# A change to a kernel

A Trainium2 kernel in raw Bass. Each change is traced through the code before it is run; then its result is given, and at the end why.

## The inputs

From the reference program:

~~~python
D_MODEL = 1024
BATCH = 1
SEQ = 256
DEPTH = 1
N_META = 16
GDN_HEADS = 8
GDN_DK = 128
GDN_DV = 128
CONV_WIDTH = 4
CHUNK = 64
ATT_HEADS = 8
ATT_KV_HEADS = 2
ATT_HD = 128
ATT_GROUP = ATT_HEADS // ATT_KV_HEADS
IDX_HEADS = 8
IDX_HD = 64
TOPK_MAX = 256
Q_BLOCK = 128
ROPE_THETA = 10000.0
D_FF = 4 * D_MODEL
EPS = 1e-6
GDN_QK_W = GDN_HEADS * GDN_DK
GDN_V_W = GDN_HEADS * GDN_DV
ATT_Q_W = ATT_HEADS * ATT_HD
ATT_KV_W = ATT_KV_HEADS * ATT_HD
SPLITS = (GDN_QK_W, GDN_QK_W, GDN_V_W, GDN_V_W, GDN_HEADS, GDN_HEADS,
          ATT_Q_W, ATT_KV_W, ATT_KV_W, IDX_HEADS * IDX_HD, IDX_HD, IDX_HEADS,
          D_MODEL, D_MODEL)
N_IN = sum(SPLITS)
DEPTH_2 = 2
HEAD_DIM = 64
MIX_HEADS = 12
MIX_WIDTH = MIX_HEADS * HEAD_DIM
MEM_HEADS = 4
MEM_WIDTH = MEM_HEADS * HEAD_DIM
MEM_LEN = 256
CONV_WIDTH_2 = 3
ROPE_DIM = HEAD_DIM // 4
ROPE_THETA_2 = 500000.0
MOBA_BLOCK = 256
MOBA_TOPK = 3
MOBA_Q_CHUNK = 16
D_FF_2 = 2816
N_EXPERTS = 8
TOP_K = 2
LN_EPS = 1e-5
def setup_inputs(seed=0):
    out = dict(first_inputs(seed))
    for name, value in second_inputs(seed + 1).items():
        if name != "x":
            out[name + "_2"] = value
    return out
def setup_inputs(seed=0):
    import zlib
    import numpy as np
    out = dict(_drawn_inputs(seed))
    spreads = {}
    factors = {'post_mlp_norm': 2.806}
    for name, (base, spread) in spreads.items():
        noise = np.random.default_rng([zlib.crc32(name.encode()), seed]).standard_normal(out[name].shape)
        drawn = base * np.exp(spread * noise) if base else spread * noise
        out[name] = jnp.asarray(drawn.astype(out[name].dtype))
    for name, factor in factors.items():
        out[name] = (out[name] * factor).astype(out[name].dtype)
    return out
~~~

## The kernel

This version passes the check below. Parts that the changes do not touch are left out, as marked.

~~~python
from contextlib import ExitStack
import numpy as np
import concourse.bass as bass
from concourse import mybir
F32 = mybir.dt.float32
I32 = mybir.dt.int32
U32 = mybir.dt.uint32
ALU = mybir.AluOpType
ACT = mybir.ActivationFunctionType
AX = mybir.AxisListType.X
P = 128
NM = 16
SEQ = 256
T = NM + SEQ
NSLOT = 4
NEG = -1e30
TAKEN = -3e38
C_IN = dict(gq=0, gk=1024, gv=2048, gz=3072, gb=4096, ga=4104, aq=4112, ak=5136, av=5392,
            iq=5648, ik=6160, iw=6224, gate_a=6232, gate_b=7256)
def shape_constants():
    i = np.arange(P)
    s, c = i[:, None], i[None, :]
    f = np.float32
    out = {}
    out["ident"] = (s == c).astype(f)
    out["ones"] = np.ones((P, P), f)
    out["U"] = (s <= c).astype(f)
    out["Us"] = (s < c).astype(f)
# ... lines 29 to 32 left out
    for b in (1, 2, 4, 8, 16, 32, 64):
        out[f"m{b}"] = ((s // (2 * b) == c // (2 * b)) & (c % (2 * b) >= b) & (s % (2 * b) < b)).astype(f)
    for name, hd, half in (("R128", 128, 64), ("R64", 64, 32), ("R16", 64, 8)):
        r = np.zeros((P, P), f)
        for m in range(P):
            if m % hd < half:
                r[m + half, m] = -1
            elif m % hd < 2 * half:
                r[m - half, m] = 1
        out[name] = r
    out["hmask"] = (s // 16 == np.arange(8)[None, :]).astype(f)
    out["Rep"] = ((s == c % 16) & (s < 16)).astype(f)
    out["CB"] = np.concatenate([np.zeros((P, P), f), np.where(c <= s, 0, NEG).astype(f)], 1)
    pos = np.arange(T, dtype=f)
    for name, dim in (("A", 128), ("I", 64)):
        inv = f(10000.0) ** (-np.arange(0, dim, 2, dtype=f) / f(dim))
        ang = pos[None, :] * inv.astype(f)[i % (dim // 2)][:, None]
        out["cos" + name] = np.cos(ang).astype(f)
        out["sin" + name] = np.sin(ang).astype(f)
    inv2 = f(500000.0) ** (-np.arange(0, 16, 2, dtype=f) / f(16))
    out["inv2"] = np.where(i % 64 < 16, inv2[i % 8], 0).astype(f)[:, None]
    out["iota8"] = np.tile(np.arange(8, dtype=f), (P, 1))
    return out
def layout():
    off, n = {}, 0
    for k, v in shape_constants().items():
        off[k] = (n, v.shape[1])
        n += v.shape[1]
    return off, n
class Queue:
    def __init__(self, name, sem):
        self.name, self.sem, self.ops, self.n, self.seen = name, sem, [], 0, {}
    def wait(self, *tokens):
        for t in tokens:
            if t is None:
                continue
            if isinstance(t, list):
                self.wait(*t)
                continue
            sem, val = t
            if self.seen.get(id(sem), 0) < val:
                self.seen[id(sem)] = val
                self.ops.append(lambda e, sem=sem, val=val: e.wait_ge(sem, val))
    def __call__(self, fn, *tokens):
        self.wait(*tokens)
        self.n += 1
        self.ops.append(lambda e, fn=fn: fn(e).then_inc(self.sem, 1))
        return (self.sem, self.n)
    def quiet(self, fn, *tokens):
        self.wait(*tokens)
        self.ops.append(fn)
    def last(self):
        return (self.sem, self.n) if self.n else None
    def play(self, e):
        for op in self.ops:
            op(e)
class Pool:
    def __init__(self, bufs):
        self.bufs, self.free, self.i = bufs, [[] for _ in bufs], 0
    def take(self):
        i = self.i
        self.i = (i + 1) % len(self.bufs)
        return i, self.bufs[i], self.free[i]
    def give(self, i, *tokens):
        self.free[i] = list(tokens)
def program(nc, A, cst, out, dbg=None):
    ctx = ExitStack()
    with ctx:
        def sb(name, shape, dt=F32):
            return ctx.enter_context(nc.sbuf_tensor(name, shape, dt))
        def sem(name):
            return ctx.enter_context(nc.semaphore(name))
        off, ncst = layout()
        ring = sb("ring", [P, NSLOT, 4096])
        C = sb("consts", [P, ncst])
        hT = sb("hT", [P, 8, T])
        nT = sb("nT", [P, 8, T])
        vec = sb("vec", [P, 224])
        sm = sb("sm", [P, 512])
        ARN = 27600
        arena = sb("arena", [P, ARN])
        bank = [ctx.enter_context(nc.psum_tensor(f"bank{i}", [P, 512], F32)) for i in range(8)]
        def cc(name, a=0, b=None):
            o, n = off[name]
            return C[:, o + a:o + (n if b is None else b)]
        PE = Queue("PE", sem("s_pe"))
        V = Queue("V", sem("s_dve"))
        S = Queue("S", sem("s_act"))
        G = Queue("G", sem("s_pool"))
        SP = Queue("SP", None)
        s_slot = [sem(f"s_slot{i}") for i in range(NSLOT)]
        n_slot = [0] * NSLOT
        s_in = [sem(f"s_in{i}") for i in range(8)]
        n_in = [0] * 8
        s_out = sem("s_out")
        PS = Pool([b[:, :] for b in bank])
        W = Pool([ring[:, i, :] for i in range(NSLOT)])
        top = [0]
        def carve(*dims):
            n = int(np.prod(dims))
            a = arena[:, top[0]:top[0] + n]
            top[0] += n
            assert top[0] <= ARN, top[0]
            if len(dims) == 2:
                a = a.rearrange("p (a b) -> p a b", a=dims[0])
            elif len(dims) == 3:
                a = a.rearrange("p (a b c) -> p a b c", a=dims[0], b=dims[1])
            return a
        smtop = [0]
        def small(n):
            a = sm[:, smtop[0]:smtop[0] + n]
            smtop[0] += n
            assert smtop[0] <= 512
            return a
        def everyone():
            return [q.last() for q in (PE, V, S, G)]
        def load_in(which, dst, src, *tokens):
            n_in[which] += 16
            SP.quiet(lambda e: e.dma_start(dst, src).then_inc(s_in[which], 16), *tokens)
            return (s_in[which], n_in[which])
        def stream(parts, shape):
            i, buf, free = W.take()
            k, n = shape
            view = buf[:, 0:k * n].rearrange("p (k n) -> p k n", k=k)
            for pick, src in parts:
                n_slot[i] += 16
                SP.quiet(lambda e, d=pick(view), s=src, i=i: e.dma_start(d, s).then_inc(s_slot[i], 16), *free)
            return i, view, (s_slot[i], n_slot[i])
        def lin(w, K, c0, ncols, rhs, n, t_rhs, evac):
            KT = K // P
            for g0 in range(0, ncols, 512):
                gw = min(512, ncols - g0)
                banks = {}
                for kb in range(0, KT, 8):
                    nk = min(8, KT - kb)
                    src = w[kb * P:(kb + nk) * P, c0 + g0:c0 + g0 + gw].rearrange("(k p) n -> p k n", p=P)
                    slot, view, tw = stream([(lambda v: v, src)], (nk, gw))
                    for mi in range(gw // P):
                        if kb == 0:
                            banks[mi] = PS.take()
                        bi, ps, free = banks[mi]
                        PE.wait(tw, t_rhs, free)
                        for k in range(nk):
                            kk = kb + k
                            f = lambda e, ps=ps, view=view, k=k, mi=mi, kk=kk, r=rhs(kk): e.matmul(
                                ps[:, 0:n], view[:, k, mi * P:(mi + 1) * P], r,
                                start=(kk == 0), stop=(kk == KT - 1))
                            if k == nk - 1:
                                t = PE(f)
                            else:
                                PE.quiet(f)
                        if kb + nk == KT:
                            PS.give(bi, evac(g0 // P + mi, ps[:, 0:n], t))
                    W.give(slot, t)
        def lin_tok(view, ncols, lhs, nk, t_w, t_lhs, m):
            bi, ps, free = PS.take()
            PE.wait(t_w, t_lhs, free)
            for k in range(nk):
                f = lambda e, ps=ps, k=k, a=lhs(k), b=view(k): e.matmul(ps[0:m, 0:ncols], a, b, start=(k == 0), stop=(k == nk - 1))
                if k == nk - 1:
                    t = PE(f)
                else:
                    PE.quiet(f)
            return bi, ps[0:m, 0:ncols], t
        def mm1(ps, lhsT, rhs, *tokens, start=True, stop=True):
            return PE(lambda e, ps=ps: e.matmul(ps, lhsT, rhs, start=start, stop=stop), *tokens)
        ident = cc("ident")
        ones = cc("ones")
        wsm = carve(8, 24)
        top_g = top[0]
        xin = carve(2, 1024)
        min_ = carve(1024)[0:NM, :]
# ... lines 205 to 229 left out
        posi = sb("posi", [P, SEQ], I32)
        t_pos = load_in(4, posi[:, :], A["positions_2"].to_broadcast([P, SEQ]))
# ... lines 232 to 243 left out
        def vcol(name, i):
            return vec[:, vrows[name] + i:vrows[name] + i + 1]
# ... lines 246 to 259 left out
        def inv_rms(sq, K, n, scale, eps, dst, t_sq):
            bi, ps, free = PS.take()
            PE.wait(t_sq, t_c, free)
            for k in range(K):
                f = lambda e, ps=ps, k=k, b=sq(k): e.matmul(ps[:, 0:n], ones, b, start=(k == 0), stop=(k == K - 1))
                if k == K - 1:
                    t = PE(f)
                else:
                    PE.quiet(f)
            t1 = S(lambda e, ps=ps: e.activation(dst, ps[:, 0:n], ACT.Sqrt, bias=eps, scale=scale), t, t_eps)
            PS.give(bi, t1)
            return V(lambda e: e.reciprocal(dst, dst), t1)
        def rms_scaled(src, n, gname, gi, dst, add, t_src):
            m = top[0]
            sq = carve(8, n)
# ... lines 275 to 291 left out
        top[0] = top_g
# ... lines 293 to 299 left out
        XP, SQ, RR = Pool(xpads), Pool(sqs), Pool(rs_)
# ... lines 301 to 331 left out
            def evac(j, ps, t):
                xi, xp, xfree = XP.take()
                t1 = S(lambda e, ps=ps: e.copy(xp[:, 3:3 + T], ps), t, xfree, t_z)
                d = dst[:, j, :]
                tv = V(lambda e: e.tensor_scalar(d, xp[:, 0:T], vcol("conv_w", w0 + j), None, ALU.mult), t1, t_vec, t_in_done)
                for u in range(1, 4):
                    tv = V(lambda e, u=u: e.scalar_tensor_tensor(out=d, in0=xp[:, u:u + T], scalar=vcol("conv_w", 24 * u + w0 + j), in1=d, op0=ALU.mult, op1=ALU.add), tv)
                XP.give(xi, tv)
                t2 = S(lambda e: e.activation(d, d, ACT.Silu), tv)
                done.append(t2)
                return t1
# ... lines 343 to 362 left out
        top[0] = mark_gdn
        g0 = everyone()
        dec = carve(17, P)
        AT = carve(17, P)
        D = carve(17, P)
        DT = carve(17, P)
# ... lines 369 to 384 left out
        t2 = V(lambda e: e.tensor_copy(gB[:, 0:16].rearrange("p (h c) -> p c h", c=2), b3[:, 0:16].rearrange("p (c h) -> p c h", c=2)), t_iw)
        t3 = V(lambda e: e.tensor_copy(gmb[:, 0:8], g3[:, 16:24]), t_g3)
        t4 = V(lambda e: e.tensor_copy(gmb[:, 8:16], b3[:, 16:24]), t_iw)
        bi, ps, free = PS.take()
# ... lines 389 to 394 left out
        bi, ps, free = PS.take()
# ... lines 396 to 399 left out
        t1 = V(lambda e, ps=ps: e.tensor_copy(GC, ps[:, 0:17]), t)
        t2 = V(lambda e, ps=ps: e.tensor_copy(GL, ps[:, 17:34]), t)
        PS.give(bi, t1, t2)
        t3 = V(lambda e: e.tensor_tensor(ekt, GL, GC, ALU.subtract), t2)
        ta = S(lambda e: e.activation(ekt, ekt, ACT.Exp), t3)
        tb = S(lambda e: e.activation(eg, GC, ACT.Exp), t1)
# ... lines 406 to 409 left out
        def tok(x, m):
            if m == 16:
                return kmeta if x is gk else vmeta
            return x[:, m // 2, NM + P * (m % 2):NM + P * (m % 2) + P]
        def bc(ap, n):
            return ap.unsqueeze(1).to_broadcast([P, n, P])
# ... lines 416 to 484 left out
        MTs.free = [list(EGs.free[0]), list(EGs.free[1]), []]
# ... lines 486 to 529 left out
        TT = DT
        t_T = [t_D[g[0]][1] for g in groups]
        t_kvs = [t for v in t_kv.values() for t in v]
        bi, ps, free = PS.take()
# ... lines 534 to 599 left out
        def evac_z(j, ps, t):
            t = S(lambda e, ps=ps: e.activation(gz[:, j, :], ps, ACT.Silu), t, g1)
            t_zz.append(t)
            return t
# ... lines 604 to 613 left out
        if dbg is not None and "yg" in dbg:
            SP.quiet(lambda e: e.dma_start(dbg["yg"], yg[:, :, 0:SEQ]).then_inc(s_out, 16), t_y)
        def rope(dst, src, rot, cosn, sinn, t_src, guard, tmp, scale=None):
            n = src.shape[-1]
            bi, ps, free = PS.take()
# ... lines 619 to 630 left out
        top[0] = mark_gdn
# ... lines 632 to 645 left out
        def roped(dst, names, rot, scale, n0):
            res = []
            t_r[id(dst)] = res
            def evac(j, ps, t):
                d = dst[:, j, :]
                t = S(lambda e, ps=ps: e.copy(d, ps), t, g2)
                res.append((d, t))
                return t
            return evac, res
        ev, raw_iq = roped(iq, None, None, None, None)
        lin(win, 1024, C_IN["iq"], 512, lambda k: nT[:, k, NM:T], SEQ, t_n, ev)
        slot, view, tw = stream([(lambda v: v[:, :, 0:64], win[:, C_IN["ik"]:C_IN["ik"] + 64].rearrange("(k p) n -> p k n", p=P)),
                                 (lambda v: v[:, :, 64:128], win[:, C_IN["ik"]:C_IN["ik"] + 64].rearrange("(k p) n -> p k n", p=P))], (8, P))
        bi, ps, t = lin_tok(lambda k: nT[:, k, :], T, lambda k: view[:, k, :], 8, tw, t_n, P)
# ... lines 660 to 664 left out
        slot, view, tw = stream([(lambda v: v, win[:, C_IN["ak"]:C_IN["ak"] + 512].rearrange("(k p) n -> p k n", p=P))], (8, 512))
# ... lines 666 to 680 left out
        t_acc = []
# ... lines 682 to 714 left out
        def attention(units, segs, guard):
# ... lines 716 to 771 left out
            def s3(i):
# ... lines 773 to 777 left out
                bi, ps, free = obank["b"]
                PE.wait(free, ts)
                for x, (j, a, n) in enumerate(use):
                    t = mm1(ps[p0:p0 + hd, qt * P:(qt + 1) * P], u["v"](j)[0:n, :], pt[0:n, j, :], start=(x == 0), stop=(x == len(use) - 1))
# ... lines 782 to 786 left out
            N = len(items)
# ... lines 788 to 794 left out
            return res
        units = [dict(q=aq[:, h, :], k=ak[:, h // 4, :], v=lambda j, h=h: av[:, j, (h // 4) * P:(h // 4 + 1) * P],
                      bias=lambda qt: mb[:, qt, 0:NM + P * (qt + 1)], nk=lambda qt: NM + P * (qt + 1),
                      hd=P, p0=0, out=yd[:, h, :], t=[t_aq[h], t_ak[h // 4], t_mb, t_av]) for h in range(8)]
        t_yd = attention(units, [(0, NM), (NM, P), (NM + P, P)], g2)
        if dbg is not None and "yd" in dbg:
            SP.quiet(lambda e: e.dma_start(dbg["yd"], yd).then_inc(s_out, 16), t_yd)
        top[0] = m_att
        g3_ = everyone()
        gate = carve(16, SEQ)
        mg = aq
        t_gate = []
        def evac_gate(j0):
            def evac(j, ps, t):
                t = S(lambda e, ps=ps: e.activation(gate[:, j0 + j, :], ps, ACT.Sigmoid), t, g3_)
                t_gate.append(t)
                return t
            return evac
        lin(win, 1024, C_IN["gate_a"], 1024, lambda k: nT[:, k, NM:T], SEQ, t_n, evac_gate(0))
        lin(win, 1024, C_IN["gate_b"], 1024, lambda k: nT[:, k, NM:T], SEQ, t_n, evac_gate(8))
        t_mg = [None] * 8
        def evac_a(j, ps, t):
            t_mg[j] = V(lambda e, ps=ps: e.tensor_tensor(mg[:, j, :], ps, gate[:, j, :], ALU.mult), t, t_gate, g3_)
            return t_mg[j]
        def evac_b(j, ps, t):
            t1 = V(lambda e, ps=ps: e.tensor_tensor(gate[:, 8 + j, :], ps, gate[:, 8 + j, :], ALU.mult), t, t_gate)
            t_mg[j] = G(lambda e: e.tensor_tensor(mg[:, j, :], mg[:, j, :], gate[:, 8 + j, :], ALU.add), t1, t_mg[j])
            return t1
        lin(A["w_branch_gdn"][0], 1024, 0, 1024, lambda k: yg[:, k, 0:SEQ], SEQ, t_y, evac_a)
        lin(A["w_branch_dsa"][0], 1024, 0, 1024, lambda k: yd[:, k, :], SEQ, t_yd, evac_b)
        def keep(dst, ts, guard):
            def evac(j, ps, t):
                if j % 2:
                    t = V(lambda e, ps=ps: e.tensor_copy(dst[:, j, :], ps), t, guard)
                else:
                    t = S(lambda e, ps=ps: e.copy(dst[:, j, :], ps), t, guard)
                ts.append(t)
                return t
            return evac
        mix, t_mix = yg, []
        lin(A["w_out"][0], 1024, 0, 1024, lambda k: mg[:, k, :], SEQ, list(t_mg), keep(gv[:, :, 0:SEQ], t_mix, g3_))
        top[0] = 0
        x2 = carve(8, SEQ)
        n2 = nT[:, :, 0:SEQ]
        top[0] = m_att
        t_x2 = rms_scaled(gv[:, :, 0:SEQ], SEQ, "post_mix_norm", 0, x2, hT[:, :, NM:T], t_mix)
        top[0] = m_att
        t_n2 = rms_scaled(x2, SEQ, "pre_mlp_norm", 0, n2, None, t_x2)
        g4 = everyone()
        top[0] = top_in
        u_ = carve(32, SEQ)
        t_u = []
        def evac_u(j, ps, t):
            t1 = S(lambda e, ps=ps: e.activation(u_[:, j, :], ps, ACT.Relu), t, g4)
            t_u.append(G(lambda e: e.tensor_tensor(u_[:, j, :], u_[:, j, :], u_[:, j, :], ALU.mult), t1))
            return t1
        lin(A["w_up"][0], 1024, 0, 4096, lambda k: n2[:, k, :], SEQ, t_n2, evac_u)
        dn, t_dn = carve(8, SEQ), []
        lin(A["w_down"][0], 4096, 0, 1024, lambda k: u_[:, k, :], SEQ, t_u, keep(dn, t_dn, g4))
        t_x3 = rms_scaled(dn, SEQ, "post_mlp_norm", 0, x2, x2, t_dn)
        if dbg is not None and "x3" in dbg:
            SP.quiet(lambda e: e.dma_start(dbg["x3"], x2).then_inc(s_out, 16), t_x3)
        g5 = everyone()
        top[0] = top_in
        memT = carve(8, SEQ)
        xm = carve(8, SEQ)
        mix2 = carve(8, SEQ)
        qm = carve(2, SEQ)
        km = carve(2, SEQ)
        vm = carve(2, 256)
        kx = carve(6, SEQ)
        vx = carve(2, 768)
        qx = carve(6, SEQ)
        cos2, sin2 = carve(SEQ), carve(SEQ)
        rtmp2 = Pool([carve(SEQ) for _ in range(3)])
        m_b2 = top[0]
        memin = carve(2, 1024)
        t_mem = load_in(6, memin, A["mem_2"][0].rearrange("(a p) d -> p a d", p=P), g5)
        t_memT = []
        for k in range(8):
            bi, ps, free = PS.take()
            PE.wait(t_mem, free)
            for a in range(2):
                t = PE(lambda e, ps=ps, a=a, k=k: e.transpose(ps[:, a * P:(a + 1) * P], memin[:, a, k * P:(k + 1) * P], ident))
            t = S(lambda e, ps=ps, k=k: e.copy(memT[:, k, :], ps[:, 0:SEQ]), t, g5)
            PS.give(bi, t)
            t_memT.append(t)
        ang, kf = carve(SEQ), carve(SEQ)
        ki = posi
        two_pi = 2 * np.pi
        t = V(lambda e: e.tensor_copy(ang, posi[:, :]), t_pos, g5)
        t = V(lambda e: e.tensor_scalar(ang, ang, cc("inv2"), None, ALU.mult), t)
        for big in (4096.0, 1.0):
            rest = two_pi * big
            parts = []
            for bits in (8, 8):
                sc = 2.0 ** (bits - 1 - np.floor(np.log2(rest)))
                p_ = float(np.floor(rest * sc) / sc)
                parts.append(p_)
                rest -= p_
            parts += [float(np.float32(rest))]
            t = V(lambda e, big=big: e.tensor_scalar(kf, ang, float(1.0 / (two_pi * big)), None, ALU.mult), t)
            t = V(lambda e: e.tensor_copy(ki[:, :], kf), t)
            t = V(lambda e: e.tensor_copy(kf, ki[:, :]), t)
            for p_ in parts:
                t = V(lambda e, p_=p_: e.scalar_tensor_tensor(out=ang, in0=kf, scalar=-p_, in1=ang, op0=ALU.mult, op1=ALU.add), t)
        for cmp_, sgn in ((ALU.is_gt, -two_pi), (ALU.is_lt, two_pi)):
            lim = float(np.pi) if sgn < 0 else -float(np.pi)
            t = V(lambda e, cmp_=cmp_, lim=lim, sgn=sgn: e.tensor_scalar(kf, ang, lim, float(sgn), cmp_, ALU.mult), t)
            t = V(lambda e: e.tensor_tensor(ang, ang, kf, ALU.add), t)
        t = V(lambda e: e.tensor_scalar(ang, ang, 3.1415925, -3.1415925, ALU.min, ALU.max), t)
        t_s2 = S(lambda e: e.activation(sin2, ang, ACT.Sin), t)
        t = S(lambda e: e.activation(kf, ang, ACT.Sin, scale=0.5), t)
        t = V(lambda e: e.tensor_tensor(kf, kf, kf, ALU.mult), t)
        t_rot = [t_s2, V(lambda e: e.tensor_scalar(cos2, kf, -2.0, 1.0, ALU.mult, ALU.add), t)]
        top[0] = m_b2
        alpha = float(4 ** 0.25)
        xcur, t_xc = x2, t_x3
        def mem_kv(layer):
            w = A["w_mem_kv_2"][layer]
            slot, view, tw = stream([(lambda v: v, w.rearrange("(k p) n -> p k n", p=P))], (8, 512))
            tk, tv = [], []
            for j in range(2):
                bi, ps, t = lin_tok(lambda k: memT[:, k, :], SEQ, lambda k, j=j: view[:, k, j * P:(j + 1) * P], 8, tw, t_memT, P)
                t = S(lambda e, ps=ps, j=j: e.copy(km[:, j, :], ps), t, g_l)
                PS.give(bi, t)
                tk.append(t)
            for c in range(2):
                bi, ps, t = lin_tok(lambda k: view[:, k, 256:512], 256, lambda k, c=c: memT[:, k, c * P:(c + 1) * P], 8, tw, t_memT, P)
                t2 = V(lambda e, ps=ps, c=c: e.tensor_copy(vm[:, c, :], ps), t, g_l)
                PS.give(bi, t2)
                tv.append(t2)
            W.give(slot, t)
            return tk + tv
        def layer_norm(src, gname, bname, li, dst, t_src):
            m = top[0]
            mu, r, sq = carve(SEQ), carve(SEQ), carve(8, SEQ)
# ... lines 932 to 948 left out
            return res
        def add_alpha(base, dst, ts, guard):
            def evac(j, ps, t):
                t = V(lambda e, ps=ps: e.scalar_tensor_tensor(out=dst[:, j, :], in0=base[:, j, :], scalar=alpha, in1=ps, op0=ALU.mult, op1=ALU.add), t, guard)
                ts.append(t)
                return t
            return evac
        def memory_units(t_q):
            return [dict(q=qm[64 * (h % 2):64 * (h % 2) + 64, h // 2, :], k=km[64 * (h % 2):64 * (h % 2) + 64, h // 2, :],
                         v=lambda j, h=h: vm[:, j, 64 * h:64 * h + 64], bias=None, nk=lambda qt: SEQ, hd=64, p0=64 * (h % 2),
                         out=mix2[64 * (h % 2):64 * (h % 2) + 64, 6 + h // 2, :], t=t_q) for h in range(4)]
        segs2 = [(0, P), (P, P)]
        def scaled(dst, ts, guard, j0=0):
            def evac(j, ps, t):
                t = S(lambda e, ps=ps: e.activation(dst[:, j - j0, :], ps, ACT.Copy, scale=0.125), t, guard)
                ts.append(t)
                return t
            return evac
        for layer in range(2):
            g_l = everyone()
            t_mkv = mem_kv(layer)
            if layer == 0:
# ... lines 971 to 976 left out
                def evac_h(j, ps, t):
                    t = V(lambda e, ps=ps: e.tensor_tensor(zp[:, j, 2:2 + SEQ], ps, uc[:, j, :], ALU.mult), t, tc_[j], g_l)
                    tz = V(lambda e: e.tensor_scalar(uc[:, j, :], zp[:, j, 0:SEQ], vcol("conv_a_2", j), None, ALU.mult), t, t_zp)
                    for u in (1, 2):
                        tz = V(lambda e, u=u: e.scalar_tensor_tensor(out=uc[:, j, :], in0=zp[:, j, u:u + SEQ], scalar=vcol("conv_a_2", 6 * u + j), in1=uc[:, j, :], op0=ALU.mult, op1=ALU.add), tz)
                    tz_.append(tz)
                    return t
                lin(wa, 1024, 1536, 768, lambda k: xcur[:, k, :], SEQ, t_xc, evac_h)
                def evac_bb(j, ps, t):
                    t = V(lambda e, ps=ps: e.tensor_tensor(mix2[:, j, :], ps, uc[:, j, :], ALU.mult), t, tz_[j], g_l)
                    tm_.append(t)
                    return t
                t_qm = []
                lin(wa, 1024, 2304, 256, lambda k: xcur[:, k, :], SEQ, t_xc, scaled(qm, t_qm, g_l))
                lin(wa, 1024, 0, 768, lambda k: xcur[:, k, :], SEQ, t_xc, evac_bb)
                t_mix2 = tm_ + attention(memory_units(t_qm + t_mkv), segs2, g_l)
            else:
                raw = []
                t_qm = []
                wq = A["w_q_b_2"][0]
                lin(wq, 1024, 0, 768, lambda k: xcur[:, k, :], SEQ, t_xc, keep(qx, raw, g_l))
                lin(wq, 1024, 768, 256, lambda k: xcur[:, k, :], SEQ, t_xc, scaled(qm, t_qm, g_l))
                t_qx = [rope(qx[:, j, :], qx[:, j, :], cc("R16"), cos2, sin2, [raw[j], t_rot], g_l, rtmp2, 0.125) for j in range(6)]
                units = [dict(q=qx[64 * (h % 2):64 * (h % 2) + 64, h // 2, :], k=kx[64 * (h % 2):64 * (h % 2) + 64, h // 2, :],
                              v=lambda j, h=h: vx[:, j, 64 * h:64 * h + 64], bias=lambda qt: cc("CB", P, 2 * P) if qt == 0 else cc("CB"),
                              nk=lambda qt: P * (qt + 1), hd=64, p0=64 * (h % 2),
                              out=mix2[64 * (h % 2):64 * (h % 2) + 64, h // 2, :], t=[t_qx[h // 2], t_kx, t_vx]) for h in range(12)]
                t_mix2 = attention(memory_units(t_qm + t_mkv) + units, segs2, g_l)
            t_s = []
            lin(A["w_o_2"][layer], 1024, 0, 1024, lambda k: mix2[:, k, :], SEQ, t_mix2, add_alpha(xcur, xm, t_s, g_l))
            top[0] = m_b2
            t_xc = layer_norm(xm, "ln1_g_2", "ln1_b_2", layer, xcur, t_s)
            if dbg is not None and f"l{layer}a" in dbg:
                SP.quiet(lambda e, layer=layer: e.dma_start(dbg[f"l{layer}a"], xcur).then_inc(s_out, 16), t_xc)
            g_f = everyone()
            if layer == 0:
                gg = carve(22, SEQ)
                t_gg = [None] * 22
                def swiglu_up(wgu, gg, t_gg, guard, base=0):
                    def evac_g(j, ps, t):
                        t_gg[j] = S(lambda e, ps=ps: e.activation(gg[:, j, :], ps, ACT.Silu), t, guard)
                        return t_gg[j]
                    def evac_u2(j, ps, t):
                        t_gg[j] = V(lambda e, ps=ps: e.tensor_tensor(gg[:, j, :], gg[:, j, :], ps, ALU.mult), t, t_gg[j])
                        return t_gg[j]
                    lin(wgu, 1024, 0, 2816, lambda k: xcur[:, k, :], SEQ, t_xc, evac_g)
                    lin(wgu, 1024, 2816, 2816, lambda k: xcur[:, k, :], SEQ, t_xc, evac_u2)
                swiglu_up(A["w_gu_dense_2"][0], gg, t_gg, g_f)
                t_s = []
                lin(A["w_down_dense_2"][0], 2816, 0, 1024, lambda k: gg[:, k, :], SEQ, list(t_gg), add_alpha(xcur, xm, t_s, g_f))
                top[0] = m_b2
                t_xc = layer_norm(xm, "ln2_g_2", "ln2_b_2", layer, xcur, t_s)
                if dbg is not None and "l0" in dbg:
                    SP.quiet(lambda e: e.dma_start(dbg["l0"], xcur).then_inc(s_out, 16), t_xc)
                g_k = everyone()
                raw, t_vx = [], []
                wkv = A["w_kv_shared_2"]
                lin(wkv, 1024, 0, 768, lambda k: xcur[:, k, :], SEQ, t_xc, keep(kx, raw, g_k))
                t_kx = [rope(kx[:, j, :], kx[:, j, :], cc("R16"), cos2, sin2, [raw[j], t_rot], g_k, rtmp2) for j in range(6)]
                for c0, nn in ((0, 512), (512, 256)):
                    slot, view, tw = stream([(lambda v: v, wkv[:, 768 + c0:768 + c0 + nn].rearrange("(k p) n -> p k n", p=P))], (8, nn))
                    for c in range(2):
                        bi, ps, t = lin_tok(lambda k: view[:, k, :], nn, lambda k, c=c: xcur[:, k, c * P:(c + 1) * P], 8, tw, t_xc, P)
                        t2 = V(lambda e, ps=ps, c=c, c0=c0, nn=nn: e.tensor_copy(vx[:, c, c0:c0 + nn], ps), t, g_k)
                        PS.give(bi, t2)
                        t_vx.append(t2)
                    W.give(slot, t)
        g_m = everyone()
        top[0] = m_b2
        acc = mix2
        grow = carve(8, SEQ)
        wr = carve(8, 8)
        t_wr = load_in(7, wr, A["w_router_2"][0].rearrange("(k p) n -> p k n", p=P), g_m)
        lg, m8b, gt2, oh = carve(2, 8), carve(2, 8), carve(2, 8), carve(2, 2, 8)
        ix = sb("ix", [P, 2, 8], U32)
        ixf = carve(2, 8)
        ge = carve(2, 8)
        t_grow = []
        for c in range(2):
            bi, ps, t = lin_tok(lambda k: wr[:, k, :], 8, lambda k, c=c: xcur[:, k, c * P:(c + 1) * P], 8, t_wr, t_xc, P)
            t = V(lambda e, ps=ps, c=c: e.tensor_copy(lg[:, c, :], ps), t, g_m)
            PS.give(bi, t)
            t = V(lambda e, c=c: e.max(m8b[:, c, :], lg[:, c, :]), t)
            t2 = V(lambda e, c=c: e.max_index(ix[:, c, :], m8b[:, c, :], lg[:, c, :]), t)
            t2 = V(lambda e, c=c: e.tensor_copy(ixf[:, c, :], ix[:, c, :]), t2)
            g_ = gt2[:, c, :]
            t = V(lambda e, c=c, g_=g_: e.tensor_tensor(g_[:, 2:3], m8b[:, c, 1:2], m8b[:, c, 0:1], ALU.subtract), t)
            t = S(lambda e, g_=g_: e.activation(g_[:, 3:4], g_[:, 2:3], ACT.Exp), t)
            t = V(lambda e, g_=g_: e.tensor_scalar(g_[:, 4:5], g_[:, 3:4], 1.0, None, ALU.add), t)
            t = V(lambda e, g_=g_: e.reciprocal(g_[:, 0:1], g_[:, 4:5]), t)
            t = V(lambda e, g_=g_: e.tensor_tensor(g_[:, 1:2], g_[:, 3:4], g_[:, 0:1], ALU.mult), t)
            for r in range(2):
                t = V(lambda e, c=c, r=r, g_=g_: e.tensor_scalar(oh[:, c, r, :], cc("iota8"), ixf[:, c, r:r + 1], g_[:, r:r + 1], ALU.is_equal, ALU.mult), t, t2)
            t = V(lambda e, c=c: e.tensor_tensor(ge[:, c, :], oh[:, c, 0, :], oh[:, c, 1, :], ALU.add), t)
            t_grow.append(t)
        t_gr = []
        for q in range(8):
            bi, ps, free = PS.take()
            PE.wait(free, t_grow)
            for c in range(2):
                t = mm1(ps[:, c * P:(c + 1) * P], ge[:, c, q:q + 1].to_broadcast([P, P]), ident)
            t = S(lambda e, ps=ps, q=q: e.copy(grow[:, q, :], ps[:, 0:SEQ]), t)
            PS.give(bi, t)
            t_gr.append(t)
        gg = carve(22, SEQ)
        tmps = Pool([carve(SEQ) for _ in range(3)])
        t_gg = [None] * 22
        t_acc = [None] * 8
        for q in range(8):
            guard = [PE.last()]
            def evac_d(j, ps, t):
                if q == 0:
                    t_acc[j] = V(lambda e, ps=ps, q=q: e.tensor_tensor(acc[:, j, :], ps, grow[:, q, :], ALU.mult), t, t_gr, g_m)
                    return t_acc[j]
                ti, tb, tfree = tmps.take()
                t1 = V(lambda e, ps=ps, q=q: e.tensor_tensor(tb, ps, grow[:, q, :], ALU.mult), t, tfree)
                t_acc[j] = G(lambda e: e.tensor_tensor(acc[:, j, :], acc[:, j, :], tb, ALU.add), t1, t_acc[j])
                tmps.give(ti, t_acc[j])
                return t1
            swiglu_up(A["w_gu_moe_2"][0, q], gg, t_gg, [guard, g_m])
            lin(A["w_down_moe_2"][0, q], 2816, 0, 1024, lambda k: gg[:, k, :], SEQ, list(t_gg), evac_d)
        t_s = []
        for j in range(8):
            t_s.append(V(lambda e, j=j: e.scalar_tensor_tensor(out=xm[:, j, :], in0=xcur[:, j, :], scalar=alpha, in1=acc[:, j, :], op0=ALU.mult, op1=ALU.add), t_acc[j]))
        top[0] = m_b2
        t_xc = layer_norm(xm, "ln2_g_2", "ln2_b_2", 1, xcur, t_s)
        g_o = everyone()
        fin = carve(2, 1024)
        for c in range(2):
            tf = []
            for hf in range(2):
                bi, ps, free = PS.take()
                PE.wait(free, t_xc)
                for k in range(4):
                    t = PE(lambda e, ps=ps, k=k, hf=hf, c=c: e.transpose(ps[:, k * P:(k + 1) * P], xcur[:, 4 * hf + k, c * P:(c + 1) * P], ident))
                if hf:
                    t = V(lambda e, ps=ps, c=c: e.tensor_copy(fin[:, c, 512:1024], ps), t, g_o)
                else:
                    t = S(lambda e, ps=ps, c=c: e.copy(fin[:, c, 0:512], ps), t, g_o)
                PS.give(bi, t)
                tf.append(t)
            SP.quiet(lambda e, c=c: e.dma_start(out[0, c * P:(c + 1) * P, :], fin[:, c, :]).then_inc(s_out, 16), tf)
        n_out = 16 * (2 + (len(dbg) if dbg is not None else 0))
        SP.quiet(lambda e: e.wait_ge(s_out, n_out))
        block = ctx.enter_context(nc.Block())
        @block.sync
        def _(e):
            SP.play(e)
        @block.tensor
        def _(e):
            PE.play(e)
        @block.vector
        def _(e):
            V.play(e)
        @block.scalar
        def _(e):
            S.play(e)
        @block.gpsimd
        def _(e):
            G.play(e)
INS = ["x", "meta_tokens", "pre_mix_norm", "w_in", "conv_w", "a_log", "dt_bias", "gdn_norm", "w_branch_gdn",
       "w_branch_dsa", "w_out", "post_mix_norm", "pre_mlp_norm", "w_up", "w_down", "post_mlp_norm", "mem_2",
       "positions_2", "w_in_a_2", "conv_a_2", "w_q_b_2", "w_kv_shared_2", "w_mem_kv_2", "w_o_2", "ln1_g_2",
       "ln1_b_2", "ln2_g_2", "ln2_b_2", "w_gu_dense_2", "w_down_dense_2", "w_router_2", "w_gu_moe_2",
       "w_down_moe_2"]
def kernel(**inputs):
    from concourse import bacc
    from concourse.bass_utils import run_bass_kernel_spmd
    nc = bacc.Bacc("TRN2", target_bir_lowering=False, num_devices=1)
    arrays, aps = {}, {}
    for name in INS:
        a = np.ascontiguousarray(inputs[name])
        arrays[f"in_{name}"] = a
        aps[name] = nc.dram_tensor(f"in_{name}", a.shape, mybir.dt.from_np(a.dtype), kind="ExternalInput").ap()
    table = np.ascontiguousarray(np.concatenate(list(shape_constants().values()), axis=1))
    arrays["in_table"] = table
    cst = nc.dram_tensor("in_table", table.shape, F32, kind="ExternalInput").ap()
    out = nc.dram_tensor("out_0", (1, SEQ, 1024), F32, kind="ExternalOutput").ap()
# ... lines 1155 to 1158 left out
~~~

## The check

Each version is built for the chip and then run in the instruction-level simulator with its race detector on. The run must end, and the outputs must be finite and agree with the reference within bounds. A version can fail by a data race, a semaphore race, a deadlock, NaN or inf, wrong values, a read of memory that it has not written, or a refusal by the build. The simulator fills memory that was never written with NaN and refuses most reads of bytes that still belong to an earlier tile.

## Change 1, to the kernel above

~~~diff
--- before.py
+++ after.py
@@ -51,6 +51,7 @@
         out["sin" + name] = np.sin(ang).astype(f)
     inv2 = f(500000.0) ** (-np.arange(0, 16, 2, dtype=f) / f(16))
     out["inv2"] = np.where(i % 64 < 16, inv2[i % 8], 0).astype(f)[:, None]
+    out["iota"] = np.tile(np.arange(2 * P, dtype=f), (P, 1))
     out["iota8"] = np.tile(np.arange(8, dtype=f), (P, 1))
     return out
 def layout():
@@ -76,7 +77,7 @@
     def __call__(self, fn, *tokens):
         self.wait(*tokens)
         self.n += 1
-        self.ops.append(lambda e, fn=fn: fn(e).then_inc(self.sem, 1))
+        self.ops.append(lambda e, fn=fn, done=self.sem: fn(e).then_inc(done, 1))
         return (self.sem, self.n)
     def quiet(self, fn, *tokens):
         self.wait(*tokens)
@@ -86,6 +87,18 @@
     def play(self, e):
         for op in self.ops:
             op(e)
+    def enter(self, sem):
+        self.kept = (self.ops, self.n, self.sem, self.seen)
+        self.ops, self.n, self.sem, self.seen = [], 0, sem, dict(self.seen)
+    def leave(self, flag, *tokens):
+        body = self.ops
+        self.ops, self.n, self.sem, self.seen = self.kept
+        self.wait(*tokens)
+        def run(e):
+            with e.If(e.value_load(flag, min_val=0, max_val=1) > 0):
+                for op in body:
+                    op(e)
+        self.ops.append(run)
 class Pool:
     def __init__(self, bufs):
         self.bufs, self.free, self.i = bufs, [[] for _ in bufs], 0
@@ -109,7 +122,7 @@
         nT = sb("nT", [P, 8, T])
         vec = sb("vec", [P, 224])
         sm = sb("sm", [P, 512])
-        ARN = 27600
+        ARN = 27200
         arena = sb("arena", [P, ARN])
         bank = [ctx.enter_context(nc.psum_tensor(f"bank{i}", [P, 512], F32)) for i in range(8)]
         def cc(name, a=0, b=None):
@@ -156,7 +169,7 @@
             view = buf[:, 0:k * n].rearrange("p (k n) -> p k n", k=k)
             for pick, src in parts:
                 n_slot[i] += 16
-                SP.quiet(lambda e, d=pick(view), s=src, i=i: e.dma_start(d, s).then_inc(s_slot[i], 16), *free)
+                SP.quiet(lambda e, d=pick(view), s=src, done=s_slot[i]: e.dma_start(d, s).then_inc(done, 16), *free)
             return i, view, (s_slot[i], n_slot[i])
         def lin(w, K, c0, ncols, rhs, n, t_rhs, evac):
             KT = K // P
@@ -856,9 +869,10 @@
             SP.quiet(lambda e: e.dma_start(dbg["x3"], x2).then_inc(s_out, 16), t_x3)
         g5 = everyone()
         top[0] = top_in
-        memT = carve(8, SEQ)
         xm = carve(8, SEQ)
         mix2 = carve(8, SEQ)
+        m_moe = top[0]
+        memT = carve(8, SEQ)
         qm = carve(2, SEQ)
         km = carve(2, SEQ)
         vm = carve(2, 256)
@@ -1042,16 +1056,16 @@
                         t_vx.append(t2)
                     W.give(slot, t)
         g_m = everyone()
-        top[0] = m_b2
-        acc = mix2
-        grow = carve(8, SEQ)
+        top[0] = m_moe
+        acc = carve(8, SEQ)
+        xt = carve(2, 1024)
         wr = carve(8, 8)
         t_wr = load_in(7, wr, A["w_router_2"][0].rearrange("(k p) n -> p k n", p=P), g_m)
         lg, m8b, gt2, oh = carve(2, 8), carve(2, 8), carve(2, 8), carve(2, 2, 8)
         ix = sb("ix", [P, 2, 8], U32)
-        ixf = carve(2, 8)
-        ge = carve(2, 8)
-        t_grow = []
+        flag = sb("flag", [P, 1], I32)
+        ixf, sel, ge, posm, cnt = carve(2, 8), carve(2, 8), carve(2, 8), carve(2, 8), carve(8)
+        t_sel, t_ge = [], []
         for c in range(2):
             bi, ps, t = lin_tok(lambda k: wr[:, k, :], 8, lambda k, c=c: xcur[:, k, c * P:(c + 1) * P], 8, t_wr, t_xc, P)
             t = V(lambda e, ps=ps, c=c: e.tensor_copy(lg[:, c, :], ps), t, g_m)
@@ -1066,35 +1080,161 @@
             t = V(lambda e, g_=g_: e.reciprocal(g_[:, 0:1], g_[:, 4:5]), t)
             t = V(lambda e, g_=g_: e.tensor_tensor(g_[:, 1:2], g_[:, 3:4], g_[:, 0:1], ALU.mult), t)
             for r in range(2):
-                t = V(lambda e, c=c, r=r, g_=g_: e.tensor_scalar(oh[:, c, r, :], cc("iota8"), ixf[:, c, r:r + 1], g_[:, r:r + 1], ALU.is_equal, ALU.mult), t, t2)
-            t = V(lambda e, c=c: e.tensor_tensor(ge[:, c, :], oh[:, c, 0, :], oh[:, c, 1, :], ALU.add), t)
-            t_grow.append(t)
-        t_gr = []
-        for q in range(8):
-            bi, ps, free = PS.take()
-            PE.wait(free, t_grow)
+                t3 = V(lambda e, c=c, r=r: e.tensor_scalar(oh[:, c, r, :], cc("iota8"), ixf[:, c, r:r + 1], None, ALU.is_equal), t2)
+            t_sel.append(V(lambda e, c=c: e.tensor_tensor(sel[:, c, :], oh[:, c, 0, :], oh[:, c, 1, :], ALU.add), t3))
+            t = V(lambda e, c=c, g_=g_: e.tensor_scalar(ge[:, c, :], oh[:, c, 0, :], g_[:, 0:1], None, ALU.mult), t, t3)
+            t_ge.append(V(lambda e, c=c, g_=g_: e.scalar_tensor_tensor(out=ge[:, c, :], in0=oh[:, c, 1, :], scalar=g_[:, 1:2], in1=ge[:, c, :], op0=ALU.mult, op1=ALU.add), t))
+        t_xt = []
+        for c in range(2):
+            for hf in range(2):
+                bi, ps, free = PS.take()
+                PE.wait(free, t_xc)
+                for k in range(4):
+                    t = PE(lambda e, ps=ps, k=k, hf=hf, c=c: e.transpose(ps[:, k * P:(k + 1) * P], xcur[:, 4 * hf + k, c * P:(c + 1) * P], ident))
+                t = S(lambda e, ps=ps, c=c, hf=hf: e.copy(xt[:, c, 512 * hf:512 * hf + 512], ps), t, g_m)
+                PS.give(bi, t)
+                t_xt.append(t)
+        t_pos = []
+        for c in range(2):
+            bi, ps, free = PS.take()
+            t = mm1(ps[:, 0:8], cc("U"), sel[:, c, :], t_sel, free, stop=(c == 0))
+            if c == 1:
+                t = mm1(ps[:, 0:8], ones, sel[:, 0, :], start=False)
+            t = V(lambda e, ps=ps, c=c: e.tensor_tensor(posm[:, c, :], ps[:, 0:8], sel[:, c, :], ALU.mult), t)
+            PS.give(bi, t)
+            t_pos.append(V(lambda e, c=c: e.tensor_scalar(posm[:, c, :], posm[:, c, :], -1.0, None, ALU.add), t))
+        bi, ps, free = PS.take()
+        mm1(ps[:, 0:8], ones, sel[:, 0, :], free, stop=False)
+        t = mm1(ps[:, 0:8], ones, sel[:, 1, :], start=False)
+        t = V(lambda e, ps=ps: e.tensor_reduce(cnt[:, 0:1], ps[:, 0:8], AX, ALU.max), t)
+        PS.give(bi, t)
+        t = V(lambda e: e.tensor_scalar(cnt[:, 1:2], cnt[:, 0:1], float(P), None, ALU.is_gt), t)
+        t_flag = V(lambda e: e.tensor_copy(flag[:, :], cnt[:, 1:2]), t)
+        Pm = Pool([carve(2, P) for _ in range(2)])
+        GP = Pool([carve(2, P) for _ in range(2)])
+        GPT = Pool([carve(SEQ) for _ in range(2)])
+        XS = Pool([carve(8, P) for _ in range(2)])
+        YE = Pool([carve(1024) for _ in range(2)])
+        gg = carve(22, P)
+        def pick(q, base, t_start):
+            pi, pm, pfree = Pm.take()
+            gi, gp, gfree = GP.take()
             for c in range(2):
-                t = mm1(ps[:, c * P:(c + 1) * P], ge[:, c, q:q + 1].to_broadcast([P, P]), ident)
-            t = S(lambda e, ps=ps, q=q: e.copy(grow[:, q, :], ps[:, 0:SEQ]), t)
-            PS.give(bi, t)
-            t_gr.append(t)
-        gg = carve(22, SEQ)
-        tmps = Pool([carve(SEQ) for _ in range(3)])
-        t_gg = [None] * 22
-        t_acc = [None] * 8
-        for q in range(8):
+                t1 = V(lambda e, c=c: e.tensor_scalar(pm[:, c, :], cc("iota", base, base + P), posm[:, c, q:q + 1], None, ALU.is_equal), t_pos, pfree, g_m, t_start)
+                t2 = V(lambda e, c=c: e.tensor_scalar(gp[:, c, :], cc("iota", base, base + P), posm[:, c, q:q + 1], ge[:, c, q:q + 1], ALU.is_equal, ALU.mult), t_pos, t_ge, gfree, g_m)
+            xi, xs, xfree = XS.take()
+            ts = []
+            for hf in range(2):
+                bi, ps, free = PS.take()
+                PE.wait(free, t1, t_xt)
+                for k in range(4):
+                    kk = 4 * hf + k
+                    for c in range(2):
+                        t = mm1(ps[:, k * P:(k + 1) * P], xt[:, c, kk * P:(kk + 1) * P], pm[:, c, :], start=(c == 0), stop=(c == 1))
+                tx = S(lambda e, ps=ps, hf=hf: e.copy(xs[:, 4 * hf:4 * hf + 4, :].rearrange("p a b -> p (a b)"), ps), t, xfree, g_m)
+                PS.give(bi, tx)
+                ts.append(tx)
+            Pm.give(pi, t)
+            ti, gt, tfree = GPT.take()
+            bi, ps, free = PS.take()
+            PE.wait(free, t2)
+            for c in range(2):
+                t = PE(lambda e, ps=ps, c=c: e.transpose(ps[:, c * P:(c + 1) * P], gp[:, c, :], ident))
+            GP.give(gi, t)
+            tg = S(lambda e, ps=ps: e.copy(gt, ps[:, 0:SEQ]), t, tfree, g_m)
+            PS.give(bi, tg)
+            return (xi, xs, ts, ti, gt, tg)
+        def expert_up(q, picked):
+            xi, xs, ts, ti, gt, tg = picked
+            t_gg = [None] * 22
             guard = [PE.last()]
-            def evac_d(j, ps, t):
-                if q == 0:
-                    t_acc[j] = V(lambda e, ps=ps, q=q: e.tensor_tensor(acc[:, j, :], ps, grow[:, q, :], ALU.mult), t, t_gr, g_m)
-                    return t_acc[j]
-                ti, tb, tfree = tmps.take()
-                t1 = V(lambda e, ps=ps, q=q: e.tensor_tensor(tb, ps, grow[:, q, :], ALU.mult), t, tfree)
-                t_acc[j] = G(lambda e: e.tensor_tensor(acc[:, j, :], acc[:, j, :], tb, ALU.add), t1, t_acc[j])
-                tmps.give(ti, t_acc[j])
-                return t1
-            swiglu_up(A["w_gu_moe_2"][0, q], gg, t_gg, [guard, g_m])
-            lin(A["w_down_moe_2"][0, q], 2816, 0, 1024, lambda k: gg[:, k, :], SEQ, list(t_gg), evac_d)
+            def evac_g(j, ps, t):
+                t_gg[j] = S(lambda e: e.activation(gg[:, j, :], ps, ACT.Silu), t, guard, g_m)
+                return t_gg[j]
+            def evac_u2(j, ps, t):
+                t_gg[j] = V(lambda e: e.tensor_tensor(gg[:, j, :], gg[:, j, :], ps, ALU.mult), t, t_gg[j])
+                return t_gg[j]
+            w = A["w_gu_moe_2"][0, q]
+            lin(w, 1024, 0, 2816, lambda k: xs[:, k, :], P, ts, evac_g)
+            lin(w, 1024, 2816, 2816, lambda k: xs[:, k, :], P, ts, evac_u2)
+            XS.give(xi, PE.last())
+            return t_gg
+        def expert_down(q, t_gg):
+            w = A["w_down_moe_2"][0, q]
+            b = [PS.take() for _ in range(2)]
+            for f0 in range(0, 22, 4):
+                nk = min(4, 22 - f0)
+                slot, view, tw = stream([(lambda v: v, w[f0 * P:(f0 + nk) * P, :].rearrange("(k p) n -> p k n", p=P))], (nk, 1024))
+                for hf in range(2):
+                    bi, ps, free = b[hf]
+                    PE.wait(tw, free, t_gg)
+                    for k in range(nk):
+                        t = PE(lambda e, ps=ps, view=view, k=k, hf=hf, f=f0 + k: e.matmul(ps, gg[:, f, :], view[:, k, 512 * hf:512 * hf + 512], start=(f == 0), stop=(f == 21)))
+                W.give(slot, t)
+            yi, ye, yfree = YE.take()
+            ts = []
+            for hf in range(2):
+                bi, ps, free = b[hf]
+                if hf:
+                    ts.append(V(lambda e, ps=ps: e.tensor_copy(ye[:, 512:1024], ps), t, yfree, g_m))
+                else:
+                    ts.append(S(lambda e, ps=ps: e.copy(ye[:, 0:512], ps), t, yfree, g_m))
+                PS.give(bi, ts[-1])
+            return yi, ye, ts
+        t_acc = [None] * 4
+        def spread(q, first, picked, made):
+            xi, xs, _, ti, gt, tg = picked
+            yi, ye, ts = made
+            for h2 in range(4):
+                bi, ps, free = PS.take()
+                PE.wait(free, ts, tg)
+                for k in range(2):
+                    kk = 2 * h2 + k
+                    t = mm1(ps[:, k * SEQ:(k + 1) * SEQ], ye[:, kk * P:(kk + 1) * P], gt)
+                av_ = acc[:, 2 * h2:2 * h2 + 2, :].rearrange("p a b -> p (a b)")
+                if first:
+                    t_acc[h2] = V(lambda e, ps=ps, av_=av_: e.tensor_copy(av_, ps), t, g_m)
+                else:
+                    t_acc[h2] = V(lambda e, ps=ps, av_=av_: e.tensor_tensor(av_, av_, ps, ALU.add), t, t_acc[h2])
+                PS.give(bi, t_acc[h2])
+            YE.give(yi, t)
+            GPT.give(ti, t)
+        def all_experts(base, first, t_start):
+            nxt = pick(0, base, t_start)
+            prev = None
+            for q in range(8):
+                cur_ = nxt
+                t_gg = expert_up(q, cur_)
+                if prev is not None:
+                    spread(q - 1, first and q == 1, *prev)
+                if q < 7:
+                    nxt = pick(q + 1, base, None)
+                made = expert_down(q, t_gg)
+                prev = (cur_, made)
+            spread(7, False, *prev)
+        all_experts(0, True, None)
+        main_slots = (list(s_slot), list(n_slot))
+        queues = (PE, V, S, G, SP)
+        before = everyone()
+        for q_, s_ in zip(queues, (sem("x_pe"), sem("x_dve"), sem("x_act"), sem("x_pool"), None)):
+            q_.enter(s_)
+            q_.wait(before)
+        s_slot[:] = [sem(f"x_slot{i}") for i in range(NSLOT)]
+        n_slot[:] = [0] * NSLOT
+        pools = (PS, W, Pm, GP, GPT, XS, YE)
+        for p_ in pools:
+            p_.free = [[] for _ in p_.bufs]
+        t_acc_main = list(t_acc)
+        all_experts(P, False, None)
+        done = everyone()
+        for q_ in queues:
+            q_.wait(done)
+        for q_ in queues:
+            q_.leave(flag[0:1, 0:1], t_flag, before)
+        s_slot[:], n_slot[:] = main_slots
+        for p_ in pools:
+            p_.free = [[] for _ in p_.bufs]
+        t_acc = [t_acc_main[j // 2] for j in range(8)]
         t_s = []
         for j in range(8):
             t_s.append(V(lambda e, j=j: e.scalar_tensor_tensor(out=xm[:, j, :], in0=xcur[:, j, :], scalar=alpha, in1=acc[:, j, :], op0=ALU.mult, op1=ALU.add), t_acc[j]))
~~~

### Trace

1. The hunks in order.
 - `shape_constants` gains `iota`, 256 columns, before `iota8`.
 - `Queue.__call__` and `stream` bind their semaphore at trace time (`done=`).
 - `Queue.enter`/`leave` are new: they record a body with its own list, count, semaphore and `seen`, then wrap it in `e.If`.
 - `ARN` goes from 27600 to 27200.
 - `memT` moves behind `xm` and `mix2`, and `m_moe` marks its start.
 - The MoE phase starts at `m_moe`: `acc`, `xt`, `sel`, `posm`, `cnt`, `flag` and five pools are new, with `gg` now (22, 128).
 - The dense experts become gather (`pick`), `expert_up`, `expert_down` and `spread`, run once in the open and once under `flag` with `x_*` semaphores.

2. Space. The constants add 256 × 4 = 1024 bytes per partition and the arena drops 400 × 4 = 1600. `flag` adds a few bytes. The SBUF total falls.
 Does the arena itself still hold? From `m_moe`: acc 2048, xt 4096, wr 4160, small ones to 4312, Pm 4824, GP 5336, GPT 5848, XS 7896, YE 9944, gg 12760. Layer 0's `gg` from the same mark runs to m_b2 = 9472 plus 5632 = 15104, so the new phase is not the largest. The GDN peak under `ARN` is partly left out and cannot be formed.

3. Routing. `oh` is now a plain one-hot, and `sel` is the sum of its two rows. `ge` is built from `oh` and `g_[:, 0:1]`, `g_[:, 1:2]`, with tokens `t, t3`, so weights and one-hots are both complete.
 Positions: for c=0, `mm1(ps[:, 0:8], cc("U"), sel[:, 0, :])` gives the inclusive count, since `U` is s <= c. For c=1, `stop=False` and then `ones` with `sel[:, 0, :]`, `start=False`, adds the first half's total in the same bank. Multiplying by `sel` and adding -1.0 gives 0-based slots for chosen tokens and -1 for others, which matches no iota entry.

4. Is the flag defined everywhere it is read? `cnt[:, 0:1]` is the maximum over eight totals from two `ones` matmuls, equal on all partitions. `is_gt` 128.0 yields 0 or 1, and `tensor_copy` writes the int32 `flag`. Every queue's `leave` waits `t_flag` before `value_load`. A token can fill one slot per expert, so no count exceeds 256, and bases 0 and 128 cover every slot.

5. `pick`, q=0, base 0. V writes pm c=0, gp c=0, pm c=1, gp c=1. PE waits `t1`, the c=1 token; the count reaches it only after both pm writes. `xt[:, c, kk*P:...]` is [tokens, 128 d] and `pm` is [tokens, slots], so the result is [d, slots], copied as four blocks into `xs`.
 Four groups share one bank: do their starts spoil one another? Each group runs c=0 with start and c=1 with stop before the next start. The Trainium skill's PSUM page says first_mm clears bits and not data, so finished columns survive. `gp` transposes to [slot, 256 tokens] in `gt`.

6. `expert_up`. `lin` with n=128 uses `ps[:, 0:128]` and `rhs` is evaluated at trace time through `r=rhs(kk)`. Column groups are 512 five times and 256 once, giving j = 0..21. `gg[:, j, :]` is written by S after `guard = [PE.last()]`.
 Does that guard cover the former reader? For q=1 it is taken after `expert_down(0)` was recorded, so it includes the last read of `gg`. V's multiply waits `t_gg[j]`. `evac_g` and `evac_u2` close over their own parameters `j, ps`, so late playing binds correctly.

7. `expert_down`. Two banks are taken and kept. Slabs f0 = 0, 4, ..., 20 have nk 4 five times and then 2; 4 × 1024 = 4096 fills a ring slot exactly. Start is only at f=0, stop only at f=21, and nothing else takes a bank between. The stationary operand `gg[:, f, :]` is [d_ff, slots] and the moving one is 512 columns, one bank. `W.give(slot, t)` holds the hf=1 last matmul; PE completes matmuls in program order, as the Trainium skill's TensorE page states. `ye` halves go to S and V from different banks.

8. `spread`. `ye[:, kk*P:...]` [slots, d] with `gt` [slots, tokens] gives [d, tokens], two 256-column results per bank, matching `acc[:, 2*h2:2*h2+2, :]`. The first trip, `spread(0, True)` at q=1, copies; q=1..6 add, and `spread(7, False)` adds the last. All `acc` blocks are written before any add.

9. Pool turns. XS: pick 0 takes buffer 0, up(0) gives it, pick 1 takes 1, up(1) gives it, pick 2 takes 0 with that token. GPT: at q=1 the order is up(1), spread(0), pick(2), so buffer 0 is returned before its reuse. YE: down(2) takes buffer 0 after spread(0) gave it. Every wait refers to an op already recorded, so no cycle can form outside the branch.

10. The reused bytes. `acc` and `xt` lie on `memT`, `qm`, `km`, `vm` and part of `kx`. Their last readers are in layer 1. The first writers, V for `lg` and `acc`, S for `xt`, SP for `wr`, carry `g_m = everyone()`, which follows those readers.

11. Entering the branch. `before = everyone()` is in the main semaphores. Each queue but SP gets a fresh semaphore, and each gets an empty list and a copy of `seen`; `s_slot` becomes `x_slot`, with counts 0. Clearing the `free` lists: is a slot refilled while still being read? `leave` places `self.wait(t_flag, before)` in the main list ahead of the branch, and SP is among the queues, so all main PE reads are over.
 Semaphore identity: without `done=self.sem` the played lambda would see the restored semaphore; the trace-time binding closes that for queue ops and stream DMAs alike.

12. Leaving. `done = everyone()` yields x tokens; G has n=0 and gives None, which `wait` skips. All five queues wait `done` inside the body, so nothing in it outlives the branch. If the branch is skipped, no x increment is made and none is awaited, since x tokens occur only inside the body: `t_acc_main` replaces `t_acc` afterwards, and `s_slot`, `n_slot` are restored.
 Does the cleared PS list then lose a wait? On both paths every queue has passed `before`, and on the taken path `done`.

13. After the branch. `layer_norm` scratch starts at offset 9472, over YE's second buffer (8920 to 9944) and `gg` (9944 to 12760). Their readers are main or body matmuls; the waits of step 12 stand on every queue first. The body of `layer_norm` is left out. `xm` and `xcur` lie outside the MoE carvings, since `m_moe` follows `xm` and `mix2`.

14. Rebound names. `t_pos`, `t_acc` and `gg` are reassigned at program level. `t_pos` and `t_acc` are tokens, consumed while recording. Layer 0's `gg` is passed into `swiglu_up` as a parameter, and its `lin` rhs is evaluated at once, so the late binding of `gg` does not reach it. `xt`, `sel`, `cnt` in left-out lambdas cannot be checked.

15. Operands. The `is_equal` scalars are fp32 [P, 1] columns. Each V op takes at most one PSUM input: `posm` pairs PSUM with SBUF `sel`, and the `acc` add pairs SBUF with PSUM. The added ops use G nowhere. Whether `e.If` and `value_load` build on PE and SP is unknown behaviour of the builder; the Trainium skill does not say.

16. Weighing. No printed line shows a fault. The riskiest access is the refill of ring slots and banks with cleared `free` lists in and after the branch; `q_.leave(flag[0:1, 0:1], t_flag, before)`, with the `q_.wait(done)` inside the body, closes it. Residual risk is the arena bound at 27200 and the branch construct at the build. The forecast is that the version should pass.

Verdict before the run: it passes the check (chance of passing: 77 in 100).

### Result

The version passed the check.

## Why change 1 passed

A near version was refused by the build:

~~~text
AssertionError: ran out of SBUF while allocating tensor posi (dt.int32[128, 256]); need 1024B, have 832B (base=228512, top=229344)
  line 1295, in kernel: program(nc, aps, cst, out)
  line 243, in program: posi = sb("posi", [P, SEQ], I32)
  line 115, in sb: return ctx.enter_context(nc.sbuf_tensor(name, shape, dt))
~~~

From that version to this one:

~~~diff
--- before.py
+++ after.py
@@ -78,5 +78,5 @@
         self.wait(*tokens)
         self.n += 1
-        self.ops.append(lambda e, fn=fn: fn(e).then_inc(self.sem, 1))
+        self.ops.append(lambda e, fn=fn, done=self.sem: fn(e).then_inc(done, 1))
         return (self.sem, self.n)
     def quiet(self, fn, *tokens):
@@ -96,5 +96,5 @@
         self.wait(*tokens)
         def run(e):
-            with e.If_ne(e.value_load(flag), 0):
+            with e.If(e.value_load(flag, min_val=0, max_val=1) > 0):
                 for op in body:
                     op(e)
@@ -123,5 +123,5 @@
         vec = sb("vec", [P, 224])
         sm = sb("sm", [P, 512])
-        ARN = 27600
+        ARN = 27200
         arena = sb("arena", [P, ARN])
         bank = [ctx.enter_context(nc.psum_tensor(f"bank{i}", [P, 512], F32)) for i in range(8)]
@@ -170,5 +170,5 @@
             for pick, src in parts:
                 n_slot[i] += 16
-                SP.quiet(lambda e, d=pick(view), s=src, i=i: e.dma_start(d, s).then_inc(s_slot[i], 16), *free)
+                SP.quiet(lambda e, d=pick(view), s=src, done=s_slot[i]: e.dma_start(d, s).then_inc(done, 16), *free)
             return i, view, (s_slot[i], n_slot[i])
         def lin(w, K, c0, ncols, rhs, n, t_rhs, evac):
~~~

The tightest place is SBUF space. `out["iota"]` adds 256 fp32 columns to `consts`, 256 × 4 = 1024 bytes in every partition. `ARN = 27200` in place of 27600 returns 400 × 4 = 1600 bytes, so the tensors allocated before `posi` shrink by 576 bytes in sum.

The near version kept `ARN = 27600`. Its message says `posi` needs 1024 bytes and 832 are left, 192 short. With the smaller arena 2432 bytes are left, `posi` leaves 1408, and `ix` (64 bytes) and `flag` (4 bytes) still fit, before any padding. The rule, from the message, is that the build refuses a tensor larger than what remains. The arena itself still held every carve, since the `assert top[0] <= ARN` did not fire.

The message stops at `posi`, allocated before the branch is recorded. It therefore says nothing of the other lines that differ between the versions.

The conditional second pass holds by the code: every queue waits `before` and `t_flag` ahead of `value_load`, and waits `done` inside the body. Tokens in the `x_` semaphores appear only within that body. Whether the checked input took the branch is not shown.

On a chip. No chip run of this version is shown, and a pass in the simulator leaves that open.

The trace in hindsight. No step's conclusion is proved false. Step 13 names only matmuls as readers, but V's multiply in `evac_u2` also reads `gg`; `before` and `done` cover V too, so its conclusion stands. Step 2 decided it: 1024 bytes against 1600, so "The SBUF total falls"; recounted, by 576 less the 4 of `flag`. Its arena marks 12760 and 15104 also recount. Step 16 ranked the cleared `free` lists as riskiest, while the near run shows that SBUF space was the place that failed.

The pass settles two open doubts: the arena peak under 27200, left open in step 2 over left-out lines, and step 15's question whether `e.If` and `value_load` build. It does not show that the branch body ran. Steps 13 and 14 rest partly on left-out lines (`layer_norm`, left-out lambdas). No second fault was named.

To carry over. When a change adds columns to a resident constant table, add up in bytes what every later SBUF allocation still needs, and check both that a shrunken arena pays for it and that the arena's largest carve still fits.
